# A change to a kernel

A Trainium2 kernel in Tile. Each change is traced through the code before it is run; then its result is given, and at the end why.

## The inputs

From the reference program:

~~~python
D_MODEL = 2048
BATCH = 1
SEQ = 256
DEPTH = 1
ATT_HEADS = 8
ATT_KV_HEADS = 2
HEAD_DIM = 128
IDX_HEADS = 8
IDX_DIM = 64
TOPK_MAX = 256
Q_BLOCK = 128
ROPE_THETA = 10000.0
ATT_SCALE = HEAD_DIM ** -0.5
IDX_SCALE = (IDX_HEADS * IDX_DIM) ** -0.5
HG_HEADS = 8
HG_KEY_DIM = 128
HG_VAL_DIM = 128
HG_CHUNK = 64
N_GROUPS = 4
EXPERTS_PER_GROUP = 8
N_EXPERTS = N_GROUPS * EXPERTS_PER_GROUP
EXPERT_FF = D_MODEL // 4
EPS = 1e-6
IN_SPLITS = (ATT_HEADS * HEAD_DIM, ATT_KV_HEADS * HEAD_DIM, ATT_KV_HEADS * HEAD_DIM,
             IDX_HEADS * IDX_DIM, IDX_DIM, IDX_HEADS,
             HG_HEADS * HG_KEY_DIM, HG_HEADS * HG_KEY_DIM, HG_HEADS * HG_VAL_DIM, HG_HEADS * HG_VAL_DIM,
             D_MODEL, D_MODEL)
IN_WIDTH = sum(IN_SPLITS)
kernel_name = 'hybrid_dsa_hgrn2_hmoe_block'
_first_inputs = setup_inputs
_narrow_inputs = setup_inputs
~~~

The reference program's inputs, by name, type and shape:

~~~text
x: float32 [1, 256, 2048]
c: float32 [1, 2048]
positions: int32 [1, 256]
w_ada: float32 [1, 2048, 12288]
b_ada: float32 [1, 12288]
g_norm1: float32 [1, 2048]
w_in: float32 [1, 2048, 10312]
g_head: float32 [1, 8, 128]
hg_lower_bounds: float32 [2, 1024]
w_attn_up: float32 [1, 1024, 2048]
w_hgrn_up: float32 [1, 1024, 2048]
w_out: float32 [1, 2048, 2048]
g_norm2: float32 [1, 2048]
w_router_group: float32 [1, 2048, 4]
b_router_group: float32 [1, 4]
w_router_expert: float32 [1, 2048, 32]
b_router_expert: float32 [1, 32]
w_exp_gate: float32 [1, 32, 2048, 512]
w_exp_up: float32 [1, 32, 2048, 512]
w_exp_down: float32 [1, 32, 512, 2048]
g_final: float32 [2048]
~~~

## The kernel

This version passes the check below. Parts that the changes do not touch are left out, as marked.

~~~python
from contextlib import ExitStack
import numpy as np
import concourse.bass as bass
from concourse import mybir
F32 = mybir.dt.float32
F32R = mybir.dt.float32r
I32 = mybir.dt.int32
AF = mybir.ActivationFunctionType
OP = mybir.AluOpType
AX = mybir.AxisListType
PSUM = bass.MemoryType.PSUM
D = 2048
S = 256
KT = D // 128
EPS = 1e-6
ATT_SCALE = 128 ** -0.5
IDX_SCALE = 512 ** -0.5
TOPK = 64
NEG = -1.0e30
LOWEST = -3.0e38
TAKEN = -3.3e38
C_HQ, C_HF, C_HI, C_HOG, C_GA, C_GH = 2120, 3144, 4168, 5192, 6216, 8264
N_EXP, CAP, FF = 32, 64, 512
R2 = 5
def _two_pi():
    parts, rest = [], 2 * np.pi
    for _ in range(2):
        m, e = np.frexp(rest)
        p = float(np.ldexp(np.floor(m * 4096), e - 12))
        parts.append(p)
        rest -= p
    return parts + [float(np.float32(rest))]
TWO_PI = _two_pi()
K_ID, K_IOTA, K_KEEP = 0, 128, 192
K_U, K_V, K_SU, K_NC, K_INV, K_CH, K_N = 192, 320, 448, 576, 704, 800, 802
# ... lines 36 to 38 left out
    same = (i[:, None] // 64) == (i[None, :] // 64)
# ... lines 40 to 44 left out
    for c0, dim in ((K_INV, 128), (K_INV + 64, 64)):
# ... lines 46 to 50 left out
class Block:
    def __init__(self, nc, tc, a, tap=None):
        self.nc, self.tc, self.a = nc, tc, a
        self.tap = tap or (lambda name, ap: None)
        with ExitStack() as ctx:
            self.ctx = ctx
            self.cst = ctx.enter_context(tc.tile_pool(name="cst", bufs=1))
            self.big = ctx.enter_context(tc.tile_pool(name="big", bufs=1))
            self.psum = ctx.enter_context(tc.tile_pool(name="ps", bufs=1, space=PSUM))
            self.n = 0
            self.sec = "a"
            with tc.tile_pool(name="dense", bufs=1, reuse_waits="tile") as self.dn:
# ... lines 63 to 69 left out
            with tc.tile_pool(name="moe", bufs=1, reuse_waits="tile") as self.moe:
                self.experts()
    def name(self, s):
        self.n += 1
        return f"{self.sec}_{s}{self.n}"
    def t8(self, shape, dt=F32):
        return self.big.tile(shape, dt, name=self.name("t8"), tag="t8", bufs=8)
    def t2(self, shape, dt=F32, tag="t2"):
        return self.dn.tile(shape, dt, name=self.name("t2"), tag=tag, bufs=25)
    def t1(self, shape, dt=F32):
        return self.dn.tile(shape, dt, name=self.name("t1"), tag="t1", bufs=6)
    def sm(self, shape, dt=F32):
        n = int(np.prod(shape[1:]))
        return self.dn.tile(shape, dt, name=self.name("sm"), tag="sm" if n <= 32 else "smm", bufs=48 if n <= 32 else 4)
    def keep(self, shape, dt=F32):
        return self.cst.tile(shape, dt, name=self.name("c"))
    def keepd(self, shape, dt=F32):
        return self.dn.tile(shape, dt, name=self.name("d"))
    def step(self, n=1):
        sec = self.sec
        for _ in range(n):
            while self.side:
                try:
                    next(self.side[0])
                    break
                except StopIteration:
                    self.side.pop(0)
        self.sec = sec
    def acc(self):
        return self.psum.tile([128, 512], F32, name=self.name("acc"), tag="acc", bufs=4)
    def misc(self):
        return self.psum.tile([128, 512], F32, name=self.name("ps"), tag="misc", bufs=3)
    def adabank(self):
        return self.psum.tile([128, 512], F32, name=self.name("ada"), tag="ada", bufs=1)
    def unit(self, src, shape):
        t = self.big.tile(shape, F32, name=self.name("u"), tag="ring", bufs=4)
        self.nc.sync.dma_start(t, src)
        return t
    def rsqrt(self, v, n):
        nc = self.nc
        sh = self.sm([128, 32], I32)
        nc.vector.tensor_scalar(sh[:, :n], v.bitcast(I32), 1, None, op0=OP.logical_shift_right)
        yi = self.sm([128, 32], I32)
        nc.vector.tensor_scalar(yi[:, :n], sh[:, :n], -1.0, float(0x5F3759DF), op0=OP.mult, op1=OP.add)
        y = yi.bitcast(F32)[:, :n]
        t = self.sm([128, 32])
        for _ in range(3):
            nc.vector.tensor_mul(t[:, :n], y, y)
            nc.vector.tensor_mul(t[:, :n], t[:, :n], v)
            nc.vector.tensor_scalar(t[:, :n], t[:, :n], -0.5, 1.5, op0=OP.mult, op1=OP.add)
            nc.vector.tensor_mul(y, y, t[:, :n])
        return y
    def mean_eps(self, ss, n):
        v = self.sm([128, 32])
        self.nc.vector.tensor_scalar(v[:, :ss.shape[-1]], ss, 1.0 / n, EPS, op0=OP.mult, op1=OP.add)
        return v[:, :ss.shape[-1]]
    def split_psum(self, ps, hi, lo, scale=1.0):
        nc = self.nc
        nc.scalar.activation(hi, ps, AF.Copy, scale=scale)
        if scale == 1.0:
            nc.vector.tensor_sub(lo, ps, hi.bitcast(F32))
        else:
            nc.vector.scalar_tensor_tensor(lo, ps, scale, hi.bitcast(F32), op0=OP.mult, op1=OP.subtract)
    def split_w(self, raw, n):
        nc = self.nc
        hi = self.dn.tile([128, 2, n], F32R, name=self.name("wr"), tag="wr", bufs=3)
        lo = self.dn.tile([128, 2, n], F32R, name=self.name("wl"), tag="wl", bufs=3)
        nc.scalar.activation(hi, raw, AF.Copy)
        nc.vector.tensor_sub(lo, raw, hi.bitcast(F32))
        return hi, lo
    def product(self, src, nk, c0, n, left, ps):
        nc = self.nc
        v = src.rearrange("(j p) c -> p j c", p=128)
        for u in range(nk // 4):
            raw = self.unit(v[:, 4 * u:4 * u + 4, c0:c0 + n], [128, 4, n])
            for q in range(2):
                hi, lo = self.split_w(raw[:, 2 * q:2 * q + 2, :], n)
                for jj in range(2):
                    j = 4 * u + 2 * q + jj
                    for t in range(2):
                        lr, ll = left(j, t)
                        self.three(ps[t][:, :n], lr, ll, hi[:, jj, :], lo[:, jj, :], j == 0, j == nk - 1)
            self.next_ada()
            self.step()
    def three(self, out, lr, ll, hi, lo, start, stop):
        mm = self.nc.tensor.matmul
        mm(out, lr, hi, start=start, stop=False)
        mm(out, lr, lo, start=False, stop=False)
        mm(out, ll, hi, start=False, stop=stop)
    def prepare(self):
# ... lines 160 to 164 left out
        crow = self.dn.tile([16, 128], F32, name="crow")
        nc.sync.dma_start(crow, a["c"].rearrange("o (r f) -> (o r) f", f=128))
        nc.sync.dma_start(k, a["consts"][:, 0:K_KEEP])
        rows = self.dn.tile([128, 128], F32, name="rows")
# ... lines 169 to 177 left out
        grow = self.dn.tile([16, 128], F32, name="grow")
        q.dma_start(grow, a["g_final"].rearrange("(r f) -> r f", f=128))
        self.k = k
        self.ident = k[:, K_ID:K_ID + 128]
        self.U, self.V, self.SU, self.NC = [kd[:, i - K_KEEP:i - K_KEEP + 128] for i in (K_U, K_V, K_SU, K_NC)]
# ... lines 183 to 190 left out
        ps = self.misc()
# ... lines 192 to 198 left out
        self.mod = {n: self.keep([128, 16]) for n in ("sc2", "sh2", "gt1", "gt2")}
# ... lines 200 to 205 left out
        ps = self.misc()
# ... lines 207 to 230 left out
        ps = self.misc()
        nc.tensor.transpose(ps[:, :16], grow, self.ident[:16, :16])
        self.gfin = self.keep([128, 16])
# ... lines 234 to 239 left out
        mx = self.t1([8, 128])
# ... lines 241 to 249 left out
        ps = self.misc()
# ... lines 251 to 254 left out
    def ada_turn(self, ps):
        nc = self.nc
        part = self.t2([128, 512])
        nc.scalar.activation(part, ps, AF.Copy)
        tp = self.misc()
        for i in range(4):
            nc.tensor.transpose(tp[:, i * 128:(i + 1) * 128], part[:, i * 128:(i + 1) * 128], self.ident)
        return tp.rearrange("p (i c r) -> p i c r", i=4, c=4)
# ... lines 263 to 279 left out
    def first_columns(self):
# ... lines 281 to 286 left out
        self.zi = [self.dn.tile([128, 584], F32, name=self.name("zi"), tag="zi", bufs=2) for _ in range(2)]
# ... lines 288 to 305 left out
        for g in range(4):
            ps = bank[g]
            v = self.ada_turn(ps)[:, :, :, 0]
            G = self.sm([128, 4, 2])
# ... lines 310 to 352 left out
    def left_h(self, j, t):
        s = slice(t * 128, (t + 1) * 128)
        return self.hr[j // 8][:, j % 8, s], self.hl[j // 8][:, j % 8, s]
    def rope_tables(self):
# ... lines 357 to 359 left out
        for t in range(2):
# ... lines 361 to 379 left out
            self.sin.append(sin)
    def rope(self, z, heads, half, t, c0):
        nc = self.nc
        n = heads * 2 * half
# ... lines 384 to 395 left out
    def attention(self):
# ... lines 397 to 470 left out
        self.yaT = [self.t8([128, 8, 256], F32R) for _ in range(2)]
        for t in range(2):
            nk = 128 * (t + 1)
            for g in range(2):
# ... lines 475 to 481 left out
                P = []
                for i2 in range(2):
# ... lines 484 to 490 left out
                    L = self.t2([128, 2, 256])
# ... lines 492 to 518 left out
        self.tap("yaT", self.yaT[0].bitcast(F32))
    def dense_columns(self, c0):
        ps = [self.acc(), self.acc()]
        self.product(self.a["w_in"][0], KT, c0, 512, self.left_h, ps)
        return ps
    def gate2(self, dst, ps, tmp):
        self.nc.scalar.activation(tmp, ps, AF.Tanh, scale=0.5)
        self.nc.vector.scalar_tensor_tensor(dst, tmp, 1.0, ps, op0=OP.add, op1=OP.mult)
    def middle_columns(self):
        self.sec = "hcol"
        nc, a = self.nc, self.a
        self.og = [[None] * 2 for _ in range(2)]
        self.f = [[None] * 2 for _ in range(2)]
        self.v = [[None] * 2 for _ in range(2)]
        for hh in range(2):
            AB = []
# ... lines 535 to 540 left out
            A, B = AB
# ... lines 542 to 571 left out
    def heads(self, x):
        return x.rearrange("p (h d) -> p h d", d=128)
    def hgrn(self):
# ... lines 575 to 583 left out
        self.yhT = [self.t8([128, 8, 256], F32R) for _ in range(2)]
        state = [None, None]
        late = []
        for hh in range(2):
            for t in range(2):
# ... lines 589 to 611 left out
                T = []
# ... lines 613 to 663 left out
        for t, hh, on, r in late:
# ... lines 665 to 677 left out
    def spread(self, col, ps):
        nc = self.nc
        dg = self.t2([128, 512])
        for i in range(4):
            nc.vector.tensor_scalar(dg[:, i * 128:(i + 1) * 128], self.ident, col[:, i:i + 1], None, op0=OP.mult)
        nc.tensor.matmul(ps, self.ones, dg, start=True, stop=True)
    def gates(self):
        self.sec = "gate"
        self.sig = [[None] * 8 for _ in range(2)]
        for c in range(8):
            ps = self.dense_columns(C_GA + 512 * c)
            for t in range(2):
                g = self.t2([128, 512])
                self.nc.scalar.activation(g, ps[t], AF.Tanh, scale=0.5)
                self.sig[t][c] = g
    def left_of(self, pair):
        def left(j, t):
            s = slice(t * 128, (t + 1) * 128)
            return pair[0][:, j, s], pair[1][:, j, s]
        return left
    def left_m(self, j, t):
        s = slice(t * 128, (t + 1) * 128)
        return self.mT[j // 8][0][:, j % 8, s], self.mT[j // 8][1][:, j % 8, s]
    def merge(self):
        self.sec = "up"
        nc, a = self.nc, self.a
        self.sec = "up"
        self.mT = [[self.t8([128, 8, 256], F32R) for _ in range(2)] for _ in range(2)]
        for c in range(4):
            pa = [self.acc(), self.acc()]
            self.product(a["w_attn_up"][0], 8, 512 * c, 512, self.left_of(self.yaT), pa)
            ph = [self.acc(), self.acc()]
            self.product(a["w_hgrn_up"][0], 8, 512 * c, 512, self.left_of(self.yhT), ph)
            for t in range(2):
                m, m2 = self.sig[t][c], self.sig[t][4 + c]
                nc.vector.scalar_tensor_tensor(m, m, 1.0, pa[t], op0=OP.add, op1=OP.mult)
                nc.vector.scalar_tensor_tensor(m2, m2, 1.0, ph[t], op0=OP.add, op1=OP.mult)
                nc.vector.tensor_add(m, m, m2)
                ps = self.misc()
                for i in range(4):
                    nc.tensor.transpose(ps[:, i * 128:(i + 1) * 128], m[:, i * 128:(i + 1) * 128], self.ident)
                s = slice(t * 128, (t + 1) * 128)
                g, j = c // 2, 4 * (c % 2)
                self.split_psum(self.heads(ps), self.mT[g][0][:, j:j + 4, s], self.mT[g][1][:, j:j + 4, s], scale=0.5)
    def router_weights(self):
        nc, a = self.nc, self.a
        q = nc.gpsimd
        wr = self.keepd([128, KT, 36])
        q.dma_start(wr[:, :, 0:4], a["w_router_group"][0].rearrange("(j p) e -> p j e", p=128))
        q.dma_start(wr[:, :, 4:36], a["w_router_expert"][0].rearrange("(j p) e -> p j e", p=128))
        br = self.keepd([128, 36])
        q.dma_start(br[:, 0:4], a["b_router_group"].to_broadcast([128, 4]))
        q.dma_start(br[:, 4:36], a["b_router_expert"].to_broadcast([128, 32]))
        self.wr, self.br = wr, br
    def router_bias(self):
        nc = self.nc
        sh2, G2 = self.mod["sh2"], self.mod["sc2"]
        nc.vector.tensor_mul(G2, G2, self.cols[:, 112:128])
        tr = self.sm([128, 36])
        nc.vector.tensor_scalar(tr, self.wr[:, 0, :], sh2[:, 0:1], None, op0=OP.mult)
        for j in range(1, KT):
            nc.vector.scalar_tensor_tensor(tr, self.wr[:, j, :], sh2[:, j:j + 1], tr, op0=OP.mult, op1=OP.add)
        ps = self.misc()
        nc.tensor.matmul(ps[:, 0:36], self.ones, tr, start=True, stop=True)
        nc.vector.tensor_add(self.br, self.br, ps[:, 0:36])
        nc.vector.tensor_mul(self.wr, self.wr, G2[:, :, None].to_broadcast([128, KT, 36]))
    def project(self):
# ... lines 745 to 747 left out
        self.x2 = [self.t8([128, D]) for _ in range(2)]
        ss = [self.sm([128, 4]) for _ in range(2)]
        rt = self.misc()
        for c in range(4):
            s = slice(512 * c, 512 * c + 512)
            gp = self.misc()
            self.spread(self.mod["gt1"][:, 4 * c:4 * c + 4], gp)
            gt = self.t2([128, 512])
            nc.scalar.activation(gt, gp, AF.Copy)
            ps = [self.acc(), self.acc()]
            self.product(a["w_out"][0], KT, 512 * c, 512, self.left_m, ps)
            for t in range(2):
                x = self.t2([128, 512])
                nc.gpsimd.dma_start(x, a["x"][0, t * 128:(t + 1) * 128, s])
                x2 = self.x2[t][:, s]
                nc.vector.tensor_mul(x2, ps[t], gt)
                nc.vector.tensor_add(x2, x2, x)
                scr = self.t2([128, 512])
                nc.scalar.activation(scr, x2, AF.Square, accum_out=ss[t][:, c:c + 1])
                tp = self.misc()
                for i in range(4):
                    nc.tensor.transpose(tp[:, i * 128:(i + 1) * 128], x2[:, i * 128:(i + 1) * 128], self.ident)
                xT = self.t2([128, 512])
                nc.vector.tensor_copy(xT, tp)
                for i in range(4):
                    nc.tensor.matmul(rt[:, 64 * t:64 * t + 36], xT[:, i * 128:(i + 1) * 128], self.wr[:, 4 * c + i, :],
                                     start=c == 0 and i == 0 and t == 0, stop=c == 3 and i == 3, skip_group_check=True)
        rstd = self.keep([128, 2])
        v = self.sm([128, 2])
        for t in range(2):
            nc.vector.tensor_reduce(v[:, t:t + 1], ss[t], axis=AX.X, op=OP.add)
        r = self.rsqrt(self.mean_eps(v, D), 2)
        nc.vector.tensor_copy(rstd, r)
        self.rstd = rstd
        self.route(rt)
    def route(self, rt):
        self.sec = "route"
        nc = self.nc
        T = lambda *s: self.sm([128, 2] + list(s))
        B = lambda x, *s: x.to_broadcast([128, 2] + list(s))
        V = nc.vector
        down = self.k[:, K_IOTA:K_IOTA + 8]
        lg = T(36)
        for t in range(2):
            V.scalar_tensor_tensor(lg[:, t, :], rt[:, 64 * t:64 * t + 36], self.rstd[:, t:t + 1], self.br, op0=OP.mult, op1=OP.add)
        self.tap("lg", lg)
        def first(values, n):
            mx = T(1)
            V.tensor_reduce(mx, values, axis=AX.X, op=OP.max)
            eq = T(n)
            V.tensor_tensor(eq, values, B(mx, n), op=OP.is_equal)
            w = T(n)
            V.tensor_scalar(w, down[:, None, 0:n].to_broadcast([128, 2, n]), -1.0, float(n), op0=OP.mult, op1=OP.add)
            V.tensor_mul(w, w, eq)
            m = T(1)
            V.tensor_reduce(m, w, axis=AX.X, op=OP.max)
            V.tensor_tensor(eq, w, B(m, n), op=OP.is_equal)
            return mx, eq
        g = lg[:, :, 0:4]
        gmax, og = first(g, 4)
        eg = T(4)
        V.tensor_sub(eg, g, B(gmax, 4))
        nc.scalar.activation(eg, eg, AF.Exp)
        pg = T(1)
        V.tensor_reduce(pg, eg, axis=AX.X, op=OP.add)
        e8 = T(8)
        tmp = T(8)
        for i in range(4):
            o = B(og[:, :, i:i + 1], 8)
            if i == 0:
                V.tensor_mul(e8, lg[:, :, 4:12], o)
            else:
                V.tensor_mul(tmp, lg[:, :, 4 + 8 * i:12 + 8 * i], o)
                V.tensor_add(e8, e8, tmp)
        m1, o1 = first(e8, 8)
        V.scalar_tensor_tensor(e8, o1, LOWEST, e8, op0=OP.mult, op1=OP.add)
        m2, o2 = first(e8, 8)
        ex = T(1)
        V.tensor_sub(ex, m2, m1)
        nc.scalar.activation(ex, ex, AF.Exp)
        den = T(1)
        V.tensor_scalar(den, ex, 1.0, None, op0=OP.add)
        V.tensor_mul(den, den, pg)
        V.reciprocal(den, den)
        w8 = T(8)
        V.tensor_mul(w8, o2, B(ex, 8))
        V.tensor_add(w8, w8, o1)
        V.tensor_mul(w8, w8, B(den, 8))
        V.tensor_add(o1, o1, o2)
        self.comb = self.keep([128, 2, 32])
        sel = self.keepd([128, 2, 32])
        for i in range(4):
            o = B(og[:, :, i:i + 1], 8)
            V.tensor_mul(sel[:, :, 8 * i:8 * i + 8], o1, o)
            V.tensor_mul(self.comb[:, :, 8 * i:8 * i + 8], w8, o)
        pos = self.misc()
        su = self.SU
        nc.tensor.matmul(pos[:, 0:32], su, sel[:, 0, :], start=True, stop=True)
        nc.tensor.matmul(pos[:, 32:64], su, sel[:, 1, :], start=False, stop=False, skip_group_check=True)
        nc.tensor.matmul(pos[:, 32:64], self.ones, sel[:, 0, :], start=False, stop=True, skip_group_check=True)
        self.pos = self.keep([128, 2, 32])
        V.scalar_tensor_tensor(self.pos, pos[:, 0:64].rearrange("p (t e) -> p t e", t=2), 1.0, sel, op0=OP.add, op1=OP.mult)
        V.tensor_scalar(self.pos, self.pos, -1.0, None, op0=OP.add)
        self.over = self.keep([128, 2, 32])
# ... lines 852 to 855 left out
        ps = self.misc()
        nc.tensor.matmul(ps[:, 0:1], self.ones, cnt, start=True, stop=True)
        self.flag = self.keep([128, 1], I32)
        V.tensor_copy(self.flag, ps[:, 0:1])
        self.tap("pos", self.pos)
        self.tap("comb", self.comb)
        for t in range(2):
            self.tap(f"x2{t}", self.x2[t])
    def slot(self, src, shape):
        tag, pool = self.ring_order[self.ring_i % len(self.ring_order)]
        self.ring_i += 1
        bufs = {"ring": 4, "t8": 8, "ring2": R2}[tag]
        t = pool.tile(shape, F32, name=self.name("u"), tag=tag, bufs=bufs)
        self.nc.sync.dma_start(t, src)
        return t
    def mt(self, shape, tag, bufs):
        return self.moe.tile(shape, F32, name=self.name(tag), tag=tag, bufs=bufs)
    def experts(self):
        self.sec = "moe"
        nc, a = self.nc, self.a
        V = nc.vector
        mm = nc.tensor.matmul
        self.ring_i = 0
        self.ring_order = [("ring", self.big)] * 4 + [("t8", self.big)] * 4 + [("ring2", self.moe)] * R2
        self.y = [self.t8([128, D]) for _ in range(2)]
        iota = self.k[:, K_IOTA:K_IOTA + CAP]
        wg = a["w_exp_gate"][0].rearrange("e (j p) f -> e p j f", p=128)
        wu = a["w_exp_up"][0].rearrange("e (j p) f -> e p j f", p=128)
        wd = a["w_exp_down"][0].rearrange("e (j p) d -> e p j d", p=128)
        for g4 in range(N_EXP // 4):
            P = []
            for t in range(2):
                p = self.mt([128, 4, CAP], "P", 4)
                for i in range(4):
                    e = 4 * g4 + i
                    V.tensor_scalar(p[:, i, :], iota, self.pos[:, t, e:e + 1], self.rstd[:, t:t + 1], op0=OP.is_equal, op1=OP.mult)
                P.append(p.rearrange("p e s -> p (e s)"))
            xg = self.gather(P)
            for pr in range(2):
                e0 = 4 * g4 + 2 * pr
                last = e0 == N_EXP - 2
                ps = self.misc()
                for t in range(2):
                    p = self.mt([128, 2, CAP], "Pc", 4)
                    for i in range(2):
                        V.tensor_scalar(p[:, i, :], iota, self.pos[:, t, e0 + i:e0 + i + 1], self.comb[:, t, e0 + i:e0 + i + 1],
                                        op0=OP.is_equal, op1=OP.mult)
                    nc.tensor.transpose(ps[:, t * 128:(t + 1) * 128], p.rearrange("p e s -> p (e s)"), self.ident)
                sc = self.mt([128, 256], "S", 3)
                V.tensor_copy(sc, ps[:, 0:256])
                gT = []
                for i in range(2):
                    e = e0 + i
                    sl = slice((2 * pr + i) * CAP, (2 * pr + i + 1) * CAP)
                    gu = self.acc()
                    for u in range(4):
                        wgu = [self.slot(w[e, :, 4 * u:4 * u + 4, :], [128, 4, FF]) for w in (wg, wu)]
                        for jj in range(4):
                            j = 4 * u + jj
                            for k in range(2):
                                mm(gu[64 * k:64 * k + 64, :], xg[j][:, sl], wgu[k][:, jj, :], start=j == 0, stop=j == KT - 1,
                                   skip_group_check=True)
                    gs = self.mt([128, FF], "gu", 2)
                    V.tensor_copy(gs, gu)
                    ps = self.misc()
                    for f in range(4):
                        nc.tensor.transpose(ps[:, f * 128:(f + 1) * 128], gs[:, f * 128:(f + 1) * 128], self.ident)
                    v = ps.rearrange("p (f s) -> p f s", f=4)
                    si = self.mt([128, 4, CAP], "si", 2)
                    nc.scalar.activation(si, v[:, :, 0:CAP], AF.Silu)
                    h = self.mt([128, 4, CAP], "hT", 4)
                    V.tensor_mul(h, si, v[:, :, CAP:2 * CAP])
                    gT.append(h)
                for c in range(4):
                    s = slice(512 * c, 512 * c + 512)
                    wdd = [self.slot(wd[e0 + i, :, :, s], [128, 4, 512]) for i in range(2)]
                    yp = self.acc()
                    for f in range(4):
                        for i in range(2):
                            mm(yp[64 * i:64 * i + 64, :], gT[i][:, f, :], wdd[i][:, f, :], start=f == 0, stop=f == 3,
                               skip_group_check=True)
                    ys = self.mt([128, 512], "ys", 3)
                    nc.scalar.activation(ys, yp, AF.Copy)
                    for t in range(2):
                        ps = self.misc()
                        mm(ps, sc[:, t * 128:(t + 1) * 128], ys, start=True, stop=True)
                        if e0 == 0:
                            V.tensor_copy(self.y[t][:, s], ps)
                        else:
                            V.tensor_add(self.y[t][:, s], self.y[t][:, s], ps)
        self.overflow(wg, wu, wd)
        for t in range(2):
            self.tap(f"y{t}", self.y[t])
        self.finish()
    def overflow(self, wg, wu, wd):
        nc, tc = self.nc, self.tc
        V = nc.vector
        mm = nc.tensor.matmul
        n = nc.values_load(self.flag[0:1, 0:1], min_val=0, max_val=2 * S)
        with tc.If(n > 0):
            P = []
            for t in range(2):
                p = self.mt([128, 2, 128], "P", 4)
                V.memset(p, 0.0)
                V.tensor_scalar(p[:, t, :], self.ident, self.rstd[:, t:t + 1], None, op0=OP.mult)
                P.append(p.rearrange("p e s -> p (e s)"))
            xg = self.gather(P)
            with tc.For_i(0, N_EXP, 1) as e:
                pg = [self.acc(), self.acc()]
                pu = [self.acc(), self.acc()]
                one = bass.ds(e, 1)
                for u in range(4):
                    wgu = [self.slot(w[one, :, 4 * u:4 * u + 4, :].rearrange("o p j f -> p (o j) f"), [128, 4, FF]) for w in (wg, wu)]
                    for jj in range(4):
                        j = 4 * u + jj
                        for t in range(2):
                            for k, ps in ((0, pg), (1, pu)):
                                mm(ps[t], xg[j][:, t * 128:(t + 1) * 128], wgu[k][:, jj, :], start=j == 0, stop=j == KT - 1)
                hT = []
                for t in range(2):
                    h = self.mt([128, FF], "ys", 3)
                    nc.scalar.activation(h, pg[t], AF.Silu)
                    V.tensor_mul(h, h, pu[t])
                    ps = self.misc()
                    for f in range(4):
                        nc.tensor.transpose(ps[:, f * 128:(f + 1) * 128], h[:, f * 128:(f + 1) * 128], self.ident)
                    x = self.mt([128, FF], "gu", 2)
                    V.tensor_copy(x, ps)
                    hT.append(x)
                for c in range(4):
                    s = slice(512 * c, 512 * c + 512)
                    w = self.slot(wd[one, :, :, s].rearrange("o p j d -> p (o j) d"), [128, 4, 512])
                    for t in range(2):
                        ps = self.misc()
                        for f in range(4):
                            mm(ps, hT[t][:, f * 128:(f + 1) * 128], w[:, f, :], start=f == 0, stop=f == 3)
                        y = self.y[t][:, s]
                        V.scalar_tensor_tensor(y, ps, self.over[:, t, one], y, op0=OP.mult, op1=OP.add)
    def gather(self, P):
        nc = self.nc
        xg = []
        for j in range(KT):
            ps = self.misc()
            for t in range(2):
                nc.tensor.matmul(ps[:, 0:256], self.x2[t][:, j * 128:(j + 1) * 128], P[t], start=t == 0, stop=t == 1)
            x = self.mt([128, 256], "xg", 22)
            nc.scalar.activation(x, ps[:, 0:256], AF.Identity, scale=self.mod["sc2"][:, j:j + 1], bias=self.mod["sh2"][:, j:j + 1])
            xg.append(x)
        return xg
    def rows_of(self, col):
        dg = self.mt([128, 512], "ys", 3)
        for i in range(4):
            self.nc.vector.tensor_scalar(dg[:, i * 128:(i + 1) * 128], self.ident, col[:, i:i + 1], None, op0=OP.mult)
        ps = self.acc()
        self.nc.tensor.matmul(ps, self.ones, dg, start=True, stop=True)
        return ps
    def finish(self):
        self.sec = "fin"
        nc, a = self.nc, self.a
        V = nc.vector
        ss = [self.mt([128, 4], "ss", 2) for _ in range(2)]
        for c in range(4):
            s = slice(512 * c, 512 * c + 512)
            gp = self.rows_of(self.mod["gt2"][:, 4 * c:4 * c + 4])
            for t in range(2):
                y = self.y[t][:, s]
                V.tensor_mul(y, y, gp)
                V.tensor_add(y, y, self.x2[t][:, s])
                scr = self.mt([128, 512], "ys", 3)
                nc.scalar.activation(scr, y, AF.Square, accum_out=ss[t][:, c:c + 1])
        v = self.mt([128, 2], "s2", 2)
        for t in range(2):
            V.tensor_reduce(v[:, t:t + 1], ss[t], axis=AX.X, op=OP.add)
        self.sm = lambda shape, dt=F32: self.moe.tile(shape, dt, name=self.name("sm"), tag="sm", bufs=8)
        r = self.rsqrt(self.mean_eps(v, D), 2)
        for c in range(4):
            s = slice(512 * c, 512 * c + 512)
            gp = self.rows_of(self.gfin[:, 4 * c:4 * c + 4])
            for t in range(2):
                y = self.y[t][:, s]
                V.scalar_tensor_tensor(y, y, r[:, t:t + 1], gp, op0=OP.mult, op1=OP.mult)
                nc.scalar.dma_start(a["out"][0, t * 128:(t + 1) * 128, s], y)
def body(nc, tc, a, tap=None):
    Block(nc, tc, a, tap)
_INS = ["x", "c", "positions", "w_ada", "b_ada", "g_norm1", "w_in", "g_head", "hg_lower_bounds", "w_attn_up", "w_hgrn_up",
        "w_out", "g_norm2", "w_router_group", "b_router_group", "w_router_expert", "b_router_expert",
        "w_exp_gate", "w_exp_up", "w_exp_down", "g_final"]
def kernel(**inputs):
# ... lines 1044 to 1049 left out
    a = {n: nc.dram_tensor(n, v.shape, mybir.dt.from_np(v.dtype), kind="ExternalInput").ap() for n, v in arrays.items()}
    a["out"] = nc.dram_tensor("out", (1, S, D), F32, kind="ExternalOutput").ap()
# ... lines 1052 to 1056 left out
~~~

## The check

Each version is built for the chip and then run in the instruction-level simulator with its race detector on. The run must end, and the outputs must be finite and agree with the reference within bounds. A version can fail by a data race, a semaphore race, a deadlock, NaN or inf, wrong values, a read of memory that it has not written, or a refusal by the build. The simulator fills memory that was never written with NaN and refuses most reads of bytes that still belong to an earlier tile. Tile gives a tile its slot at its first write; tiles of one tag take their slots in the order in which the code first writes them, while other ready work may be reordered; a deadlock over slots is found when the kernel is built. The race detector takes semaphore waits and drains, with what follows from them, as order. Queue order serves between TensorE's matmuls and transposes, except in the row-tile case below; on another engine it does not order a compute instruction's write after an earlier compute instruction's read, whatever the distance. It also counts as data races, when nothing orders them, two engines on one PSUM bank and 32-partition quadrant, reads included; two matmuls from different row tiles of one tiling mode into one bank and quadrant; and two Pool instructions in which different Q7 cores both read or both write the same 16 partitions, the cores being counted from each operand's start partition. A wait on an engine's compute instruction covers its earlier compute instructions. Most reads of SBUF or PSUM bytes last written under another tensor's name are refused, padding included.

## Change 1, to the kernel above

~~~diff
--- before.py
+++ after.py
@@ -21,7 +21,7 @@
 TAKEN = -3.3e38
 C_HQ, C_HF, C_HI, C_HOG, C_GA, C_GH = 2120, 3144, 4168, 5192, 6216, 8264
 N_EXP, CAP, FF = 32, 64, 512
-R2 = 5
+R2 = 6
 def _two_pi():
     parts, rest = [], 2 * np.pi
     for _ in range(2):
@@ -80,7 +80,7 @@
         return self.dn.tile(shape, dt, name=self.name("t1"), tag="t1", bufs=6)
     def sm(self, shape, dt=F32):
         n = int(np.prod(shape[1:]))
-        return self.dn.tile(shape, dt, name=self.name("sm"), tag="sm" if n <= 32 else "smm", bufs=48 if n <= 32 else 4)
+        return self.dn.tile(shape, dt, name=self.name("sm"), tag="sm" if n <= 32 else "smm", bufs=40 if n <= 32 else 8)
     def keep(self, shape, dt=F32):
         return self.cst.tile(shape, dt, name=self.name("c"))
     def keepd(self, shape, dt=F32):
@@ -114,8 +114,13 @@
         y = yi.bitcast(F32)[:, :n]
         t = self.sm([128, 32])
         for _ in range(3):
-            nc.vector.tensor_mul(t[:, :n], y, y)
-            nc.vector.tensor_mul(t[:, :n], t[:, :n], v)
+            if n <= 2:
+                for i in range(n):
+                    nc.vector.scalar_tensor_tensor(t[:, i:i + 1], y[:, i:i + 1], v[:, i:i + 1], y[:, i:i + 1],
+                                                   op0=OP.mult, op1=OP.mult)
+            else:
+                nc.vector.tensor_mul(t[:, :n], y, y)
+                nc.vector.tensor_mul(t[:, :n], t[:, :n], v)
             nc.vector.tensor_scalar(t[:, :n], t[:, :n], -0.5, 1.5, op0=OP.mult, op1=OP.add)
             nc.vector.tensor_mul(y, y, t[:, :n])
         return y
@@ -704,15 +709,15 @@
         self.sec = "up"
         self.mT = [[self.t8([128, 8, 256], F32R) for _ in range(2)] for _ in range(2)]
         for c in range(4):
-            pa = [self.acc(), self.acc()]
-            self.product(a["w_attn_up"][0], 8, 512 * c, 512, self.left_of(self.yaT), pa)
-            ph = [self.acc(), self.acc()]
-            self.product(a["w_hgrn_up"][0], 8, 512 * c, 512, self.left_of(self.yhT), ph)
-            for t in range(2):
-                m, m2 = self.sig[t][c], self.sig[t][4 + c]
-                nc.vector.scalar_tensor_tensor(m, m, 1.0, pa[t], op0=OP.add, op1=OP.mult)
-                nc.vector.scalar_tensor_tensor(m2, m2, 1.0, ph[t], op0=OP.add, op1=OP.mult)
-                nc.vector.tensor_add(m, m, m2)
+            for k, (w, left) in enumerate((("w_attn_up", self.yaT), ("w_hgrn_up", self.yhT))):
+                ps = [self.acc(), self.acc()]
+                self.product(a[w][0], 8, 512 * c, 512, self.left_of(left), ps)
+                for t in range(2):
+                    m = self.sig[t][4 * k + c]
+                    nc.vector.scalar_tensor_tensor(m, m, 1.0, ps[t], op0=OP.add, op1=OP.mult)
+            for t in range(2):
+                m = self.sig[t][c]
+                nc.vector.tensor_add(m, m, self.sig[t][4 + c])
                 ps = self.misc()
                 for i in range(4):
                     nc.tensor.transpose(ps[:, i * 128:(i + 1) * 128], m[:, i * 128:(i + 1) * 128], self.ident)
@@ -729,6 +734,8 @@
         q.dma_start(br[:, 0:4], a["b_router_group"].to_broadcast([128, 4]))
         q.dma_start(br[:, 4:36], a["b_router_expert"].to_broadcast([128, 32]))
         self.wr, self.br = wr, br
+        self.rev = self.keepd([128, 8])
+        nc.vector.tensor_scalar(self.rev, self.k[:, K_IOTA:K_IOTA + 8], -1.0, 8.0, op0=OP.mult, op1=OP.add)
     def router_bias(self):
         nc = self.nc
         sh2, G2 = self.mod["sh2"], self.mod["sc2"]
@@ -756,19 +763,24 @@
             nc.scalar.activation(gt, gp, AF.Copy)
             ps = [self.acc(), self.acc()]
             self.product(a["w_out"][0], KT, 512 * c, 512, self.left_m, ps)
+            x2 = []
             for t in range(2):
                 x = self.t2([128, 512])
                 nc.gpsimd.dma_start(x, a["x"][0, t * 128:(t + 1) * 128, s])
-                x2 = self.x2[t][:, s]
-                nc.vector.tensor_mul(x2, ps[t], gt)
-                nc.vector.tensor_add(x2, x2, x)
+                x2.append(self.x2[t][:, s])
+                nc.vector.tensor_mul(x2[t], ps[t], gt)
+                nc.vector.tensor_add(x2[t], x2[t], x)
                 scr = self.t2([128, 512])
-                nc.scalar.activation(scr, x2, AF.Square, accum_out=ss[t][:, c:c + 1])
+                nc.scalar.activation(scr, x2[t], AF.Square, accum_out=ss[t][:, c:c + 1])
+            for t in range(2):
                 tp = self.misc()
                 for i in range(4):
-                    nc.tensor.transpose(tp[:, i * 128:(i + 1) * 128], x2[:, i * 128:(i + 1) * 128], self.ident)
+                    nc.tensor.transpose(tp[:, i * 128:(i + 1) * 128], x2[t][:, i * 128:(i + 1) * 128], self.ident)
                 xT = self.t2([128, 512])
-                nc.vector.tensor_copy(xT, tp)
+                if t:
+                    nc.vector.tensor_copy(xT, tp)
+                else:
+                    nc.scalar.activation(xT, tp, AF.Copy)
                 for i in range(4):
                     nc.tensor.matmul(rt[:, 64 * t:64 * t + 36], xT[:, i * 128:(i + 1) * 128], self.wr[:, 4 * c + i, :],
                                      start=c == 0 and i == 0 and t == 0, stop=c == 3 and i == 3, skip_group_check=True)
@@ -783,63 +795,52 @@
     def route(self, rt):
         self.sec = "route"
         nc = self.nc
-        T = lambda *s: self.sm([128, 2] + list(s))
-        B = lambda x, *s: x.to_broadcast([128, 2] + list(s))
         V = nc.vector
-        down = self.k[:, K_IOTA:K_IOTA + 8]
-        lg = T(36)
-        for t in range(2):
-            V.scalar_tensor_tensor(lg[:, t, :], rt[:, 64 * t:64 * t + 36], self.rstd[:, t:t + 1], self.br, op0=OP.mult, op1=OP.add)
-        self.tap("lg", lg)
-        def first(values, n):
-            mx = T(1)
-            V.tensor_reduce(mx, values, axis=AX.X, op=OP.max)
-            eq = T(n)
-            V.tensor_tensor(eq, values, B(mx, n), op=OP.is_equal)
-            w = T(n)
-            V.tensor_scalar(w, down[:, None, 0:n].to_broadcast([128, 2, n]), -1.0, float(n), op0=OP.mult, op1=OP.add)
-            V.tensor_mul(w, w, eq)
-            m = T(1)
-            V.tensor_reduce(m, w, axis=AX.X, op=OP.max)
-            V.tensor_tensor(eq, w, B(m, n), op=OP.is_equal)
+        T = lambda n, m: self.sm([128, n, m])
+        g, e = T(2, 4), T(8, 8)
+        for t in range(2):
+            for out, c0, n in ((e[:, 4 * t:4 * t + 4, :].rearrange("p g e -> p (g e)"), 4, 32), (g[:, t, :], 0, 4)):
+                V.scalar_tensor_tensor(out, rt[:, 64 * t + c0:64 * t + c0 + n], self.rstd[:, t:t + 1], self.br[:, c0:c0 + n],
+                                       op0=OP.mult, op1=OP.add)
+        self.tap("g", g)
+        self.tap("e", e)
+        def first(v, r, n):
+            mx, eq, m = T(r, 1), T(r, n), T(r, 1)
+            V.tensor_reduce(mx, v, axis=AX.X, op=OP.max)
+            V.tensor_tensor(eq, v, mx.to_broadcast([128, r, n]), op=OP.is_equal)
+            V.tensor_mul(eq, eq, self.rev[:, None, 0:n].to_broadcast([128, r, n]))
+            V.tensor_reduce(m, eq, axis=AX.X, op=OP.max)
+            V.tensor_tensor(eq, eq, m.to_broadcast([128, r, n]), op=OP.is_equal)
             return mx, eq
-        g = lg[:, :, 0:4]
-        gmax, og = first(g, 4)
-        eg = T(4)
-        V.tensor_sub(eg, g, B(gmax, 4))
+        m1, o1 = first(e, 8, 8)
+        gmax, og = first(g, 2, 4)
+        e2 = T(8, 8)
+        V.scalar_tensor_tensor(e2, o1, LOWEST, e, op0=OP.mult, op1=OP.add)
+        eg = T(2, 4)
+        V.tensor_sub(eg, g, gmax.to_broadcast([128, 2, 4]))
         nc.scalar.activation(eg, eg, AF.Exp)
-        pg = T(1)
+        m2, o2 = first(e2, 8, 8)
+        pg = T(2, 1)
         V.tensor_reduce(pg, eg, axis=AX.X, op=OP.add)
-        e8 = T(8)
-        tmp = T(8)
-        for i in range(4):
-            o = B(og[:, :, i:i + 1], 8)
-            if i == 0:
-                V.tensor_mul(e8, lg[:, :, 4:12], o)
-            else:
-                V.tensor_mul(tmp, lg[:, :, 4 + 8 * i:12 + 8 * i], o)
-                V.tensor_add(e8, e8, tmp)
-        m1, o1 = first(e8, 8)
-        V.scalar_tensor_tensor(e8, o1, LOWEST, e8, op0=OP.mult, op1=OP.add)
-        m2, o2 = first(e8, 8)
-        ex = T(1)
+        sel = self.keepd([128, 2, 32])
+        self.comb = self.keep([128, 2, 32])
+        sel8 = sel.rearrange("p t (g e) -> p (t g) e", e=8)
+        comb8 = self.comb.rearrange("p t (g e) -> p (t g) e", e=8)
+        og1 = og.rearrange("p t g -> p (t g)")[:, :, None].to_broadcast([128, 8, 8])
+        V.tensor_add(sel8, o1, o2)
+        V.tensor_mul(sel8, sel8, og1)
+        ex = T(8, 1)
         V.tensor_sub(ex, m2, m1)
         nc.scalar.activation(ex, ex, AF.Exp)
-        den = T(1)
+        den = T(8, 1)
         V.tensor_scalar(den, ex, 1.0, None, op0=OP.add)
-        V.tensor_mul(den, den, pg)
+        d24 = den.rearrange("p (t g) o -> p t (g o)", t=2)
+        V.tensor_mul(d24, d24, pg.to_broadcast([128, 2, 4]))
         V.reciprocal(den, den)
-        w8 = T(8)
-        V.tensor_mul(w8, o2, B(ex, 8))
-        V.tensor_add(w8, w8, o1)
-        V.tensor_mul(w8, w8, B(den, 8))
-        V.tensor_add(o1, o1, o2)
-        self.comb = self.keep([128, 2, 32])
-        sel = self.keepd([128, 2, 32])
-        for i in range(4):
-            o = B(og[:, :, i:i + 1], 8)
-            V.tensor_mul(sel[:, :, 8 * i:8 * i + 8], o1, o)
-            V.tensor_mul(self.comb[:, :, 8 * i:8 * i + 8], w8, o)
+        V.tensor_mul(d24, d24, og)
+        V.tensor_mul(comb8, o2, ex.to_broadcast([128, 8, 8]))
+        V.tensor_add(comb8, comb8, o1)
+        V.tensor_mul(comb8, comb8, den.to_broadcast([128, 8, 8]))
         pos = self.misc()
         su = self.SU
         nc.tensor.matmul(pos[:, 0:32], su, sel[:, 0, :], start=True, stop=True)
@@ -861,11 +862,13 @@
         self.tap("comb", self.comb)
         for t in range(2):
             self.tap(f"x2{t}", self.x2[t])
-    def slot(self, src, shape):
+    def room(self, shape):
         tag, pool = self.ring_order[self.ring_i % len(self.ring_order)]
         self.ring_i += 1
         bufs = {"ring": 4, "t8": 8, "ring2": R2}[tag]
-        t = pool.tile(shape, F32, name=self.name("u"), tag=tag, bufs=bufs)
+        return pool.tile(shape, F32, name=self.name("u"), tag=tag, bufs=bufs)
+    def slot(self, src, shape):
+        t = self.room(shape)
         self.nc.sync.dma_start(t, src)
         return t
     def mt(self, shape, tag, bufs):
@@ -877,7 +880,11 @@
         mm = nc.tensor.matmul
         self.ring_i = 0
         self.ring_order = [("ring", self.big)] * 4 + [("t8", self.big)] * 4 + [("ring2", self.moe)] * R2
-        self.y = [self.t8([128, D]) for _ in range(2)]
+        self.z = [self.t8([128, D]) for _ in range(2)]
+        gt2 = self.moe.tile([128, D], F32, name="gt2")
+        for c in range(4):
+            ps = self.rows_of(self.mod["gt2"][:, 4 * c:4 * c + 4])
+            V.tensor_copy(gt2[:, 512 * c:512 * c + 512], ps)
         iota = self.k[:, K_IOTA:K_IOTA + CAP]
         wg = a["w_exp_gate"][0].rearrange("e (j p) f -> e p j f", p=128)
         wu = a["w_exp_up"][0].rearrange("e (j p) f -> e p j f", p=128)
@@ -890,19 +897,11 @@
                     e = 4 * g4 + i
                     V.tensor_scalar(p[:, i, :], iota, self.pos[:, t, e:e + 1], self.rstd[:, t:t + 1], op0=OP.is_equal, op1=OP.mult)
                 P.append(p.rearrange("p e s -> p (e s)"))
-            xg = self.gather(P)
+            xg = []
+            if g4:
+                self.gather(P, xg, KT)
             for pr in range(2):
                 e0 = 4 * g4 + 2 * pr
-                last = e0 == N_EXP - 2
-                ps = self.misc()
-                for t in range(2):
-                    p = self.mt([128, 2, CAP], "Pc", 4)
-                    for i in range(2):
-                        V.tensor_scalar(p[:, i, :], iota, self.pos[:, t, e0 + i:e0 + i + 1], self.comb[:, t, e0 + i:e0 + i + 1],
-                                        op0=OP.is_equal, op1=OP.mult)
-                    nc.tensor.transpose(ps[:, t * 128:(t + 1) * 128], p.rearrange("p e s -> p (e s)"), self.ident)
-                sc = self.mt([128, 256], "S", 3)
-                V.tensor_copy(sc, ps[:, 0:256])
                 gT = []
                 for i in range(2):
                     e = e0 + i
@@ -910,6 +909,7 @@
                     gu = self.acc()
                     for u in range(4):
                         wgu = [self.slot(w[e, :, 4 * u:4 * u + 4, :], [128, 4, FF]) for w in (wg, wu)]
+                        self.gather(P, xg, 4 * u + 4)
                         for jj in range(4):
                             j = 4 * u + jj
                             for k in range(2):
@@ -926,6 +926,17 @@
                     h = self.mt([128, 4, CAP], "hT", 4)
                     V.tensor_mul(h, si, v[:, :, CAP:2 * CAP])
                     gT.append(h)
+                ps = self.misc()
+                for t in range(2):
+                    p = self.mt([128, 2, CAP], "Pc", 4)
+                    for i in range(2):
+                        V.tensor_scalar(p[:, i, :], iota, self.pos[:, t, e0 + i:e0 + i + 1], self.comb[:, t, e0 + i:e0 + i + 1],
+                                        op0=OP.is_equal, op1=OP.mult)
+                    nc.tensor.transpose(ps[:, t * 128:(t + 1) * 128], p.rearrange("p e s -> p (e s)"), self.ident)
+                sc = self.mt([128, 256], "S", 2)
+                nc.scalar.activation(sc, ps[:, 0:256], AF.Copy)
+                if e0 == N_EXP - 2:
+                    self.prepare_finish()
                 for c in range(4):
                     s = slice(512 * c, 512 * c + 512)
                     wdd = [self.slot(wd[e0 + i, :, :, s], [128, 4, 512]) for i in range(2)]
@@ -934,20 +945,19 @@
                         for i in range(2):
                             mm(yp[64 * i:64 * i + 64, :], gT[i][:, f, :], wdd[i][:, f, :], start=f == 0, stop=f == 3,
                                skip_group_check=True)
-                    ys = self.mt([128, 512], "ys", 3)
-                    nc.scalar.activation(ys, yp, AF.Copy)
+                    ys = self.mt([128, 512], "ys", 4)
+                    V.tensor_mul(ys, yp, gt2[:, s])
                     for t in range(2):
                         ps = self.misc()
                         mm(ps, sc[:, t * 128:(t + 1) * 128], ys, start=True, stop=True)
-                        if e0 == 0:
-                            V.tensor_copy(self.y[t][:, s], ps)
-                        else:
-                            V.tensor_add(self.y[t][:, s], self.y[t][:, s], ps)
-        self.overflow(wg, wu, wd)
-        for t in range(2):
-            self.tap(f"y{t}", self.y[t])
+                        V.tensor_add(self.z[t][:, s], (self.x2 if e0 == 0 else self.z)[t][:, s], ps)
+                    if e0 == N_EXP - 2:
+                        self.scale_columns(c)
+        self.overflow(wg, wu, wd, gt2)
+        for t in range(2):
+            self.tap(f"z{t}", self.z[t])
         self.finish()
-    def overflow(self, wg, wu, wd):
+    def overflow(self, wg, wu, wd, gt2):
         nc, tc = self.nc, self.tc
         V = nc.vector
         mm = nc.tensor.matmul
@@ -959,7 +969,10 @@
                 V.memset(p, 0.0)
                 V.tensor_scalar(p[:, t, :], self.ident, self.rstd[:, t:t + 1], None, op0=OP.mult)
                 P.append(p.rearrange("p e s -> p (e s)"))
-            xg = self.gather(P)
+            self.ring_i, self.ring_order = 0, [("ring", self.big)] * 2
+            room = [self.room([128, 8, 256]) for _ in range(2)]
+            self.ring_i, self.ring_order = 0, [("ring2", self.moe)] * R2
+            xg = self.gather(P, [], KT, [room[j // 8][:, j % 8, :] for j in range(KT)])
             with tc.For_i(0, N_EXP, 1) as e:
                 pg = [self.acc(), self.acc()]
                 pu = [self.acc(), self.acc()]
@@ -973,7 +986,7 @@
                                 mm(ps[t], xg[j][:, t * 128:(t + 1) * 128], wgu[k][:, jj, :], start=j == 0, stop=j == KT - 1)
                 hT = []
                 for t in range(2):
-                    h = self.mt([128, FF], "ys", 3)
+                    h = self.mt([128, FF], "ys", 4)
                     nc.scalar.activation(h, pg[t], AF.Silu)
                     V.tensor_mul(h, h, pu[t])
                     ps = self.misc()
@@ -989,52 +1002,65 @@
                         ps = self.misc()
                         for f in range(4):
                             mm(ps, hT[t][:, f * 128:(f + 1) * 128], w[:, f, :], start=f == 0, stop=f == 3)
-                        y = self.y[t][:, s]
-                        V.scalar_tensor_tensor(y, ps, self.over[:, t, one], y, op0=OP.mult, op1=OP.add)
-    def gather(self, P):
-        nc = self.nc
-        xg = []
-        for j in range(KT):
+                        y = self.mt([128, 512], "ys", 4)
+                        V.tensor_mul(y, ps, gt2[:, s])
+                        z = self.z[t][:, s]
+                        V.scalar_tensor_tensor(z, y, self.over[:, t, one], z, op0=OP.mult, op1=OP.add)
+            for c in range(4):
+                self.scale_columns(c)
+    def gather(self, P, xg, upto, room=None):
+        nc = self.nc
+        while len(xg) < upto:
+            j = len(xg)
             ps = self.misc()
             for t in range(2):
                 nc.tensor.matmul(ps[:, 0:256], self.x2[t][:, j * 128:(j + 1) * 128], P[t], start=t == 0, stop=t == 1)
-            x = self.mt([128, 256], "xg", 22)
+            x = room[j] if room else self.mt([128, 256], "xg", 22)
             nc.scalar.activation(x, ps[:, 0:256], AF.Identity, scale=self.mod["sc2"][:, j:j + 1], bias=self.mod["sh2"][:, j:j + 1])
             xg.append(x)
         return xg
     def rows_of(self, col):
-        dg = self.mt([128, 512], "ys", 3)
+        dg = self.mt([128, 512], "ys", 4)
         for i in range(4):
             self.nc.vector.tensor_scalar(dg[:, i * 128:(i + 1) * 128], self.ident, col[:, i:i + 1], None, op0=OP.mult)
         ps = self.acc()
         self.nc.tensor.matmul(ps, self.ones, dg, start=True, stop=True)
         return ps
+    def prepare_finish(self):
+        nc = self.nc
+        self.zg = [self.t8([128, D]) for _ in range(2)]
+        self.ss = [self.mt([128, 4], "ss", 2) for _ in range(2)]
+        self.gf = []
+        for c in range(4):
+            ps = self.rows_of(self.gfin[:, 4 * c:4 * c + 4])
+            for i in range(2):
+                x = self.mt([128, 256], "xg", 22)
+                nc.scalar.activation(x, ps[:, 256 * i:256 * i + 256], AF.Copy)
+                self.gf.append(x)
+    def scale_columns(self, c):
+        nc = self.nc
+        for t in range(2):
+            z = self.z[t][:, 512 * c:512 * c + 512]
+            scr = self.mt([128, 512], "ys", 4)
+            nc.scalar.activation(scr, z, AF.Square, accum_out=self.ss[t][:, c:c + 1])
+            for i in range(2):
+                s = slice(512 * c + 256 * i, 512 * c + 256 * i + 256)
+                nc.vector.tensor_mul(self.zg[t][:, s], self.z[t][:, s], self.gf[2 * c + i])
     def finish(self):
         self.sec = "fin"
         nc, a = self.nc, self.a
         V = nc.vector
-        ss = [self.mt([128, 4], "ss", 2) for _ in range(2)]
-        for c in range(4):
-            s = slice(512 * c, 512 * c + 512)
-            gp = self.rows_of(self.mod["gt2"][:, 4 * c:4 * c + 4])
-            for t in range(2):
-                y = self.y[t][:, s]
-                V.tensor_mul(y, y, gp)
-                V.tensor_add(y, y, self.x2[t][:, s])
-                scr = self.mt([128, 512], "ys", 3)
-                nc.scalar.activation(scr, y, AF.Square, accum_out=ss[t][:, c:c + 1])
         v = self.mt([128, 2], "s2", 2)
         for t in range(2):
-            V.tensor_reduce(v[:, t:t + 1], ss[t], axis=AX.X, op=OP.add)
+            V.tensor_reduce(v[:, t:t + 1], self.ss[t], axis=AX.X, op=OP.add)
         self.sm = lambda shape, dt=F32: self.moe.tile(shape, dt, name=self.name("sm"), tag="sm", bufs=8)
         r = self.rsqrt(self.mean_eps(v, D), 2)
         for c in range(4):
             s = slice(512 * c, 512 * c + 512)
-            gp = self.rows_of(self.gfin[:, 4 * c:4 * c + 4])
-            for t in range(2):
-                y = self.y[t][:, s]
-                V.scalar_tensor_tensor(y, y, r[:, t:t + 1], gp, op0=OP.mult, op1=OP.mult)
-                nc.scalar.dma_start(a["out"][0, t * 128:(t + 1) * 128, s], y)
+            nc.scalar.activation(self.zg[0][:, s], self.zg[0][:, s], AF.Copy, scale=r[:, 0:1])
+            V.tensor_scalar(self.zg[1][:, s], self.zg[1][:, s], r[:, 1:2], None, op0=OP.mult)
+            for t in range(2):
+                nc.sync.dma_start(a["out"][0, t * 128:(t + 1) * 128, s], self.zg[t][:, s])
 def body(nc, tc, a, tap=None):
     Block(nc, tc, a, tap)
 _INS = ["x", "c", "positions", "w_ada", "b_ada", "g_norm1", "w_in", "g_head", "hg_lower_bounds", "w_attn_up", "w_hgrn_up",
~~~

### Trace

1. Hunks in order.
- `R2` 5→6; `sm` bufs 48→40, `smm` 4→8.
- `rsqrt`: for `n <= 2`, one `scalar_tensor_tensor` per column.
- `merge`: each `acc` pair is consumed right after its product.
- `router_weights`: new `self.rev` [128,8].
- `project`: `t` loop split; `xT` for t=0 is copied by ScalarE.
- `route`: top-2 over all 8 (t, group) rows; `T` changes signature, `B` is removed.
- `slot` split into `room` plus DMA.
- `experts`: `z` replaces `y`; new `gt2` [128,2048]; lazy `gather` for g4=0; `S` moved, 2 bufs; `ys` 4 bufs.
- `overflow`: `room` tiles in `ring`, loop weights in `ring2`, `scale_columns` repeated.
- `prepare_finish`, `scale_columns`: `zg` (`t8`), `ss`, `gf` (`xg`).
- `finish`: scales `zg`, stores from `nc.sync`.

2. SBUF in the expert phase, bytes per partition. `moe`: P 4096, xg 22528, Pc 2048, S 2048, gu 4096, si 2048, hT 4096, ys 8192, ring2 49152, gt2 8192, sm 1024, ss and s2 about 128: 107,648. `big` at 8 KiB a tile: 8×8192 + 4×8192 = 98,304. Sum 205,952. The Trainium skill, "SBUF — State Buffer", gives about 208 KiB usable, leaving about 6,900 for `cst`. Printed `keep` tiles (`mod` 256, `gfin` 64, `comb`/`pos`/`over` 768, `rstd`, `flag`) take about 1,150, and `k` at 192 columns would add 768. The remaining `cst` tiles are left out; about 5,000 bytes are free for them. In `dense`, `sm` gives up 1,024 bytes and `smm` goes from four 288-byte slots to eight 256-byte slots, 896 more, by the printed shapes.

3. `rsqrt`: `(y*v)*y` equals the old `y*y*v`. In both printed calls `v` is a [128,2] SBUF slice from `mean_eps`, so `v[:, i:i + 1]` is an fp32 pointer scalar. Both columns of `t` are written before `t[:, :n]` is read.

4. `merge`: k=0 updates `sig[t][c]`, k=1 updates `sig[t][4 + c]`, then `tensor_add(m, m, self.sig[t][4 + c])`. Same values, and each pair is read before the next product. The inner `ps = self.misc()` rebinds the name only after both `acc` pairs are consumed.

5. `project`: do the `rt` written-bits survive? The matmul order is still c, t, i, and `start=True` falls only on (0,0,0). It clears the bank's bits, so columns 64:100 overwrite at t=1, i=0 and add afterwards. `misc` has 3 slots: `rt` throughout, `gp` freed by the `gt` copy, so the two `tp` tiles fit. ScalarE reads `tp` of t=0 and VectorE reads `tp` of t=1, two live tiles in two banks.

6. `route` values. `rev` = 8,7,…,1; for n=4 the slice is 8,7,6,5, all positive, so `eq*rev` has a single nonzero maximum at the first tie. Row `4t+g` of `e` holds `rt` columns `64t+4+8g…`, matching `br[:, 4:36]`. `sel8` and `og1` use the same `(t g)` order. `den` = 1/((1+ex)·pg), finite since ex ≤ 1 and pg ≥ 1, then multiplied by `og` through the view `d24`. `comb8` = (o1 + o2·ex)·den, zero outside the chosen group. `smm` tiles live: `e`, `o1`, `e2`, `o2`, 4 of 8. The printed lines of `route` make twelve `sm` tiles against 40. Each first `scalar_tensor_tensor` has one PSUM tensor input. Lines 852 to 855, the call site of `router_weights` (which now needs `self.k`) and the earlier `sm` users are left out.

7. Does `t8` (8 slots) run out once `zg` arrives? `ring_order` has 14 entries; a pair takes 16+8 = 24 `slot` calls.
- First pair: `t8` at calls 4–7 and 18–21; `x2` 2 + `z` 2 + 4 = 8.
- Middle pair, e0=16: calls 192–215, `t8` at 200–203 and 214–215, each freed by its matmuls.
- Last pair: `wdd` starts at 15×24+16 = 376, 376 mod 14 = 12. c=0 takes ring2 (12,13), c=1 ring (0,1), c=2 ring (2,3), c=3 `t8` (4,5).
The previous `t8` weights, calls 368–371, belong to expert 31, u=0,1, and are freed before `scale_columns(0)` first writes `zg[0]` and `zg[1]`. At c=3: `x2` 2, `z` 2, `zg` 2, `wdd` 2 = 8 exactly. The c=3 DMAs come after the `zg` first writes in tag order, and those depend only on c=0 work. The overflow takes no `t8`, because `self.ring_order` is reset to `ring`, then `ring2`.

8. `xg` tag, 22 slots: 16 of group 7 plus 8 `gf` is 24. The seventh and eighth `gf` need two releases. `xg[0]` and `xg[1]` are last read by expert 31's gate/up matmuls, which precede `prepare_finish` and need nothing from it. In the `If`, `x = room[j]` keeps `gather` off this tag while `gf` stays live.

9. Lazy `gather`: for g4=0, e=0, u=0 fills j=0–3 before `xg[j]` is read, u=3 fills 12–15; later calls find `len(xg)` = 16. Its `start=t == 0` matmuls hit a `misc` bank, while the open `gu` group is in an `acc` bank, so its bits are untouched.

10. Values. `gt2` is fully written by four copies before `V.tensor_mul(ys, yp, gt2[:, s])`. `gt2` is the same on every row, so scaling before the `sc` matmul equals scaling after. At e0=0 `z = x2 + ps` writes all four column blocks for both t; later pairs add. `gf[2 * c + i]` covers columns 512c+256i, the slice `s` used in `scale_columns`. `zg` = z·gfin, times `r` in `finish`, as before. `sc` is written ahead of the c loop that reads it.

11. Overflow. `room` tiles are 8×256×4 = 8,192 bytes, 2 of 4 `ring` slots, each column block written by its `gather` activation. A loop trip makes 12 `ring2` tiles over 6 slots. `acc` holds `pg` and `pu`, 4 of 4, and no `rows_of` runs inside. `ys`: `h` is freed by its transposes, each `y` by the next VectorE instruction. After the loop `scale_columns` rewrites `ss` and `zg`; each ACTIVATE's `accum_out` is read as that instruction's own row sum. If the branch is skipped, the values written at the last pair stand.

12. New neighbours. The `scr` Square and the `zg` multiply both only read `z` in SBUF. Both halves of the `gfin` bank are read by ScalarE alone. The removed blocks held no manual waits; Tile derives every semaphore from the tile accesses. In `finish`, `AF.Copy` takes `scale=r[:, 0:1]`; the Trainium skill, "ScalarE: Activation LUTs", allows a [128,1] pointer as scale. Each store reads a `zg` slice after its in-place scaling.

13. Weighing. No printed line gives a certain fault. The possible ones, by order of meeting: a build refusal for space if unprinted `cst` tiles exceed about 5,000 bytes, then a slot shortage at 40 `sm` buffers in unprinted code. The riskiest new access is the c=3 `wdd` pair taking the last two `t8` slots beside `zg`; it is closed by the index 376 mod 14 = 12 and by `self.ring_order = 0, [("ring2", self.moe)] * R2` keeping the overflow off `t8`. The version should pass.

Verdict before the run: it passes the check (chance of passing: 72 in 100).

### Result

The version passed the check.

## Why change 1 passed

A near version deadlocked:

~~~text
DeadlockException: Deadlock detected!
Tile moe_u2520_11015 (needed by I-10863, BassTileLoopBlock from kernel.py::974) is waiting for a slot of tag 't8' of pool 'big' (bufs=8); all of that tag's slots are held by moe_t81298_6501, moe_t81299_6502, moe_t82420_10612, moe_t82421_10613, moe_u2474_10797, moe_u2475_10798, out_t81131_5676, out_t81132_5677.
If the tiles on a line above must be live at the same time, raise bufs= for their tag or give some of them another tag.
  line 1076, in kernel: with tile.TileContext(nc) as tc:
~~~

From that version to this one:

~~~diff
--- before.py
+++ after.py
@@ -970,5 +970,7 @@
                 V.tensor_scalar(p[:, t, :], self.ident, self.rstd[:, t:t + 1], None, op0=OP.mult)
                 P.append(p.rearrange("p e s -> p (e s)"))
+            self.ring_i, self.ring_order = 0, [("ring", self.big)] * 2
             room = [self.room([128, 8, 256]) for _ in range(2)]
+            self.ring_i, self.ring_order = 0, [("ring2", self.moe)] * R2
             xg = self.gather(P, [], KT, [room[j // 8][:, j % 8, :] for j in range(KT)])
             with tc.For_i(0, N_EXP, 1) as e:
~~~

The tightest place is tag `t8` of pool `big` (`bufs=8`). The change adds `self.zg = [self.t8([128, D]) for _ in range(2)]`, so `x2`, `z` and `zg` hold six slots while `overflow` runs, and two remain. The rule, stated in the message: tiles of a tag that must be live together need a slot each, and the build finds the shortage.

Without the two resets, `room` continues the 14-entry `ring_order`. After 16 pairs of 24 `slot` calls `ring_i` is 384, and 384 mod 14 = 6, so calls 384 and 385 are both `t8`. The two `room` tiles back `xg`, which every loop trip reads, so they stay live through `For_i`: 6 + 2 = 8. The twelve loop calls, 386 to 397, end on entries 4 and 5, `t8` again. That fits the message: `moe_u2520_11015` waits on `t8`, held by four `moe_t8` tiles (likely `z`, `zg`), `moe_u2474_10797` and `moe_u2475_10798` (likely `room`), and two `out_t8` tiles (likely `x2`).

`self.ring_i, self.ring_order = 0, [("ring", self.big)] * 2` puts `room` in `ring`, and `[("ring2", self.moe)] * R2` keeps the loop weights in `ring2`, so `overflow` takes no `t8` slot. Before change 1 there was no `zg` or `room`: `x2` and `y` held four slots and left four.

On a chip. No chip run of this version is shown, and a pass in the simulator leaves that open.

The trace in hindsight. The forecast was right. Step 7 decided it: it counted `t8` at exactly 8 for c=3 of the last pair (376 mod 14 = 12) and named the two `ring_order` resets as what keeps `overflow` off `t8`, the lines the near version lacked. Step 2 (unprinted `cst` tiles), step 6 (lines 852 to 855, the call site of `router_weights`, earlier `sm` users) rested on left-out lines; the pass settles the space, `sm` at 40 buffers and those call sites for the build and simulator. Step 11 assumed a repeated `accum_out` overwrites `ss`; whether the `If` branch was taken is not shown, so that stays open.

To carry over. When a change adds long-lived tiles to a tag that a rotating slot order also draws from, compute the rotation index at each later call, including inside `If` and `For_i`, and count the tiles live across the loop against `bufs`.
